# A change to a kernel

A Trainium2 kernel in raw Bass. Each change is traced through the code before it is run; then its result is given, and at the end why.

## The inputs

From the reference program:

~~~python
D_MODEL = 1024
BATCH = 1
SEQ = 512
DEPTH = 2
N_MIXERS = 2
N_POOL_LAYERS = (DEPTH + N_MIXERS - 1) // N_MIXERS
N_MLA_LAYERS = DEPTH // N_MIXERS
EXPAND = 2
POOL_WIDTH = EXPAND * D_MODEL
POOL_WINDOWS = (2, 4, 8, 16)
N_POOL_GROUPS = len(POOL_WINDOWS)
POOL_GROUP = POOL_WIDTH // N_POOL_GROUPS
N_HEADS = 16
QK_NOPE_DIM = 128
QK_ROPE_DIM = 64
QK_HEAD_DIM = QK_NOPE_DIM + QK_ROPE_DIM
V_HEAD_DIM = 128
Q_LORA_RANK = 384
KV_LORA_RANK = 256
MLA_WIDTH = N_HEADS * V_HEAD_DIM
MLA_IN_WIDTH = Q_LORA_RANK + KV_LORA_RANK + QK_ROPE_DIM + MLA_WIDTH
ROPE_THETA = 10000.0
Q_BLOCK = 128
EPS = 1e-6
DEPTH_2 = 1
CHUNK = 64
SGU_CHUNK = 128
HEAD_DIM = 64
D_ATTN = D_MODEL // 2
N_ATTN_HEADS = D_ATTN // HEAD_DIM
D_SGU = D_MODEL // 2
SGU_GROUP_DIM = 64
N_SGU_GROUPS = D_SGU // SGU_GROUP_DIM
D_MIX = D_ATTN + D_SGU
D_IN = 3 * D_ATTN + N_ATTN_HEADS + 2 * D_SGU
D_FF = -(-8 * D_MODEL // (3 * 256)) * 256
_drawn_inputs = setup_inputs
def setup_inputs(seed=0):
    out = dict(first_inputs(seed))
    for name, value in second_inputs(seed + 1).items():
        if name != "x":
            out[name + "_2"] = value
    return out
def setup_inputs(seed=0):
    import zlib
    import numpy as np
    out = dict(_drawn_inputs(seed))
    spreads = {}
    factors = {'pool_norm': 3.101,
     'pool_scale': 4.881,
     'mla_norm': 8.0,
     'mla_q_norm': 8.0,
     'mla_kv_norm': 8.0,
     'sgu_ln_g_2': 5.489,
     'sgu_ln_b_2': 32.084}
    for name, (base, spread) in spreads.items():
        noise = np.random.default_rng([zlib.crc32(name.encode()), seed]).standard_normal(out[name].shape)
        drawn = base * np.exp(spread * noise) if base else spread * noise
        out[name] = __import__('jax').numpy.asarray(drawn.astype(out[name].dtype))
    for name, factor in factors.items():
        out[name] = (out[name] * factor).astype(out[name].dtype)
    return out
~~~

## The kernel

This version passes the check below. Parts that the changes do not touch are left out, as marked.

~~~python
from contextlib import ExitStack
import numpy as np
import concourse.bass as bass
from concourse import mybir
P = 128
S = 512
NB = S // P
D = 1024
DC = D // P
POOL_W = 2048
WINDOWS = (2, 4, 8, 16)
PAD = max(WINDOWS)
PC = POOL_W // P
PG = PC // len(WINDOWS)
POOL_ORDER = [PG * (len(WINDOWS) - 1 - n % len(WINDOWS)) + n // len(WINDOWS) for n in range(PC)]
HEADS, NOPE, ROPE, VD = 16, 128, 64, 128
HALF = ROPE // 2
QC, KC = 384 // P, 256 // P
LC = QC + KC
MLA_SCALE = float(NOPE + ROPE) ** -0.5
GH = P // HALF
GROUPS = HEADS // GH
FOX_HEADS, FOX_D = 8, 64
# ... lines 24 to 33 left out
ZN = PC - 3
# ... lines 35 to 46 left out
COLUMNS = {name: sum(n for _, n in COLUMN_SIZES[:i]) for i, (name, _) in enumerate(COLUMN_SIZES)}
N_COLUMNS = sum(n for _, n in COLUMN_SIZES)
TILE_SIZES = (("pool_u", PC), ("pool_z", PC), ("pool_group", PC * PG // 8), ("pool_out", PC), ("mla_in", LC + 1 + ZN + 1),
              ("heads", 5 * GROUPS - 1), ("mla_late", PC - ZN), ("mla_out", PC), ("mix_qk", 9), ("mix_v", 4), ("mix_z", 8),
              ("mix_out", DC), ("ffn_up", 2 * FC), ("ffn_down", FC))
TILE = {name: sum(n for _, n in TILE_SIZES[:i]) for i, (name, _) in enumerate(TILE_SIZES)}
N_TILES = sum(n for _, n in TILE_SIZES)
RING = 4
RAW = 2
HALF_D = D // 2
AHEAD = RING - 1
GROUP_TILES = ((("k", 0), ("rope", 0), ("rope", 1)), (("k", 1), ("q", 0), ("q", 1)), (("k", 2), ("q", 2)),
               (("k", 3), ("q", 3)), tuple(("v", b) for b in range(NB)))
UNITS = [(kind, g, j) for g in range(GROUPS) for tile in GROUP_TILES for kind, j in tile]
UNIT = {u: i for i, u in enumerate(UNITS)}
# ... lines 62 to 67 stand in the diff
        if (kind, j) in tile:
            before = tile[:tile.index((kind, j))]
            return i, 0 if kind == "v" else sum(CHUNKS_OF[k] for k, _ in before)
EARLY = LC + 1 + ZN - 3
def group_tile(g, i):
    return TILE["mla_in"] + EARLY if (g, i) == (0, 0) else TILE["heads"] - 1 + len(GROUP_TILES) * g + i
def sweep(engine, n, tail=0, first=0):
    turn_1, turns = max(1, -(-first // RING)), (n - tail) // RING
    done = min(turn_1 * RING, n)
    for unit in range(first, done):
        yield 0, unit
    if turns > turn_1 + 1:
        with engine.Fori(turn_1, turns) as turn:
            for j in range(RING):
                yield turn, j
        done = turns * RING
    for unit in range(done, n):
        yield 0, unit
def starts(turn, j, n):
    return isinstance(turn, int) and j < n
class NormSemaphores:
    def __init__(self, sem, stage, before, chunks, common):
        self.before, self.chunks = before, chunks
        self.mean, self.prepared, self.inv, self.xg_hi, self.xg_lo = common
        self.x_ready = sem(f"{stage}_x_ready") if stage != "pool" else None
        self.squared = sem(f"{stage}_squared")
        self.summed = sem(f"{stage}_summed")
class HeadSemaphores:
    def __init__(self, sem, kind):
        self.scores = sem(f"{kind}_scores")
        self.peaks = sem(f"{kind}_peaks")
# ... lines 99 to 104 left out
def build(nc, x_in, stream, columns, counts_in, positions, rows_in, w_s, spill, xg_spill, out):
# ... lines 106 to 110 left out
    with ctx:
        def sem(name):
            return ctx.enter_context(nc.semaphore(name))
# ... lines 114 to 120 left out
        def plain(ap):
            return ap.bitcast(f32)
# ... lines 123 to 156 left out
        y_hi = place(48, "y_hi", [P, PC, S], f32r)
        y_lo = place(16, "y_lo", [P, PC, S], f32r)
# ... lines 159 to 161 left out
        cos, sin = place(154.5, "cos", [P, S]), place(156.5, "sin", [P, S])
# ... lines 163 to 175 left out
        turned_1, turned_2 = place(72, "turned_1", [P, S]), place(74, "turned_2", [P, S])
        rope_t, rope_2 = place(143, "rope_t", [P, S]), place(108, "rope_2", [P, S])
        turned_hi, turned_lo = (place(145 + 4 * i, f"turned_hl_{i}", [P, 2, S], f32r) for i in range(2))
# ... lines 179 to 207 left out
        bank = [ctx.enter_context(nc.psum_tensor(f"bank{b}", [P, S], f32)) for b in range(8)]
# ... lines 209 to 218 left out
        norm = {n: NormSemaphores(sem, n, before, DC * i, common)
                for i, (n, before) in enumerate((("pool", 0), ("mla", 1), ("mix", 2), ("ffn", 4)))}
# ... lines 221 to 227 left out
        y_hi_done, y_lo_done = sem("y_hi_done"), sem("y_lo_done")
        chunk_done = sem("chunk_done")
        pos_in, angle_ready, table_done = sem("pos_in"), sem("angle_ready"), sem("table_done")
        mla_evac, lat_squared, lat_summed = sem("mla_evac"), sem("lat_squared"), sem("lat_summed")
        lat_mean, lat_prepared, lat_inv = sem("lat_mean"), sem("lat_prepared"), sem("lat_inv")
        lat_ready, lat_hi_done, lat_lo_done = sem("lat_ready"), sem("lat_hi_done"), sem("lat_lo_done")
        rope_k_summed = sem("rope_k_summed")
        rope_k_ready, rope_k_hi_done, rope_k_lo_done = sem("rope_k_ready"), sem("rope_k_hi_done"), sem("rope_k_lo_done")
        mz_silu = sem("mz_silu")
        x_spilled, x_back = sem("x_spilled"), sem("x_back")
# ... lines 238 to 244 stand in the diff
        inv_t_sum, inv_t_ready = sem("inv_t_sum"), sem("inv_t_ready")
        v_summed, fv_hi_done, fv_lo_done = sem("v_summed"), sem("fv_hi_done"), sem("fv_lo_done")
        f_summed, gate_abs_ready, gate_log, log_f_ready = sem("f_summed"), sem("gate_abs_ready"), sem("gate_log"), sem("log_f_ready")
        c_summed, c_hi_done, c_ready = sem("c_summed"), sem("c_hi_done"), sem("c_ready")
        head_stacked = [sem(f"head_stacked_{i}") for i in range(2)]
# ... lines 250 to 264 left out
        def unit_tile(u):
            return group_tile(u[1], unit_place(u[0], u[2])[0])
        def ends_tile(u):
            return GROUP_TILES[unit_place(u[0], u[2])[0]][-1] == (u[0], u[2])
        def wait_unit(engine, u):
            if ends_tile(u):
                engine.wait_ge(tile_used, unit_tile(u) + 1)
            else:
                engine.wait_ge(unit_done, sum(not ends_tile(o) for o in UNITS[:UNIT[u] + 1]))
        def by_scalar(u):
            return u[0] == "rope" and u[1] > 0 and u[2] == 1
        def evacuated(u):
            return sum(not by_scalar(o) for o in UNITS[:UNIT[u] + 1])
        def hi_units(u):
            return sum(o[0] != "rope" for o in UNITS[:UNIT[u] + 1])
# ... lines 280 to 286 left out
        def _(sp):
# ... lines 288 to 291 left out
            def load(turn, j):
                if not starts(turn, j, RAW):
                    sp.wait_ge(tile_lo, turn * RING + (j - RAW + 1))
                    sp.dma_start(raw[:, j % RAW, :], stream[turn * RING + j]).then_inc(tile_loaded[j % RAW], 16)
            def rope_rows(g, part, halves):
                if part == 0:
                    sp.wait_ge(turned_hi_done, 2 * g + 2)
                else:
                    sp.wait_ge(turned_lo_done, 2 * g + 2)
                for i in halves:
                    source, at = (turned_hi, turned_lo)[part], HALF * (2 * part + i)
                    for h in range(GH):
                        sp.dma_start(plain(rope_q[at:at + HALF, g % 2, h, :]),
                                     plain(source[HALF * h:HALF * h + HALF, i, :])).then_inc(rope_q_in, 16)
            def reload(i):
                first, n = ZX_AT.index((i, 0)), ZX_PARTS[i][1]
# ... lines 308 to 320 stand in the diff
            for i in range(3):
                reload(i)
            load(0, TILE["heads"] + 5 * GROUPS + 1)
            sp.wait_ge(tile_used, group_tile(GROUPS - 1, GH) + 1)
            reload(3)
            def stack_head(h):
                pair, rows, slot = h // 2, slice(FOX_D * (h % 2), FOX_D * (h % 2 + 1)), plain(stacked[:, h % 2])
# ... lines 328 to 333 left out
                for at, which, source in ((0, 0, fq_hi), (FOX_D, 0, fq_lo), (0, 1, fq_hi), (0, 2, fk_hi), (FOX_D, 2, fk_hi),
                                          (0, 3, fk_lo)):
                    sp.dma_start(slot[at:at + FOX_D, which, :], plain(source[rows, pair, :])).then_inc(head_stacked[h % 2], 16)
                for at, which, part in ((FOX_D, 1, 0), (FOX_D + 2, 3, 2)):
                    sp.dma_start(slot[at:at + 2, which, :], plain(c_parts[h:h + 1, part:part + 2, :])).then_inc(head_stacked[h % 2], 16)
            for turn, j in sweep(sp, TILE["mix_z"] + 3, first=TILE["heads"] + 5 * GROUPS + 2):
                load(turn, j)
            for h in range(FOX_HEADS):
                load(0, TILE["mix_z"] + 3 + h)
                stack_head(h)
            load(0, TILE["mix_z"] + 3 + FOX_HEADS)
            sp.wait_ge(fox.scores, 3 * FOX_HEADS)
            sp.dma_start(x[:], spill).then_inc(x_back, 16)
            for turn, j in sweep(sp, N_TILES, first=TILE["mix_z"] + 4 + FOX_HEADS):
                load(turn, j)
# ... lines 349 to 352 left out
        def _(pool):
# ... lines 354 to 360 left out
                               pattern=[[-1, P]], channel_multiplier=1).then_inc(patterns, 1)
            pool.affine_select(out=upper[:], in_=upper[:], compare_op=ALU.is_ge, fill=0.0, base=0,
                               pattern=[[1, P]], channel_multiplier=-1).then_inc(patterns, 1)
            def low_tiles(n, first=0):
                for turn, j in sweep(pool, n, first=first):
# ... lines 366 to 374 stand in the diff
                for k in chunks:
                    pool.wait_ge(y_hi_done, PC + k + 1)
                    pool.tensor_tensor(y_lo[:, k, :], z[:, k, :], plain(y_hi[:, k, :]), ALU.subtract).then_inc(y_lo_done, 1)
            for step, blocks in enumerate(((0, 1), (2, 3), (0, 1), (2, 3))):
                n = TILE["mix_z"] + 8 + min(step, 2)
                if n > first:
                    low_tiles(n, first=first)
                    first = n
                for b in blocks:
                    if step < 2:
# ... lines 385 to 389 left out
                        pool.tensor_tensor(zv[:, b, :], zv[:, b, :], ln_b[:], ALU.add).then_inc(zvn_ready, 1)
                    else:
                        pool.wait_ge(zvn_hi_done, b + 1)
                        pool.tensor_tensor(zvn_lo[:, b, :], zv[:, b, :], plain(zvn_hi[:, b, :]), ALU.subtract).then_inc(zvn_lo_done, 1)
            low_tiles(N_TILES, first=first)
        @block.scalar
        def _(act):
            own = [0]
            def settle(instruction):
                own[0] += 1
                instruction.then_inc(asteps, 1)
                act.wait_ge(asteps, own[0])
            def split_tile(stage, turn, j):
# ... lines 403 to 409 left out
            def norm_in_chunk(n, k, xg, sq, sqsum, gain):
                act.wait_ge(n.x_ready, k + 1)
# ... lines 412 to 415 left out
            def norm_root(n):
                act.wait_ge(n.prepared, n.before + 1)
# ... lines 418 to 441 left out
            for n in range(PC):
                split_tile("pool_z", 0, n)
                if n in (6, 9):
                    i = (n - 6) // 3
                    act.wait_ge(angle_ready, i + 1)
                    act.activation((sin, cos)[i][:], reduced[:], ACT.Sin).then_inc(table_done, 1)
# ... lines 448 to 456 left out
            def y_high(k, before=0):
                act.wait_ge(mla.out if before else y_ready, k + 1)
                act.activation(y_hi[:, k, :], z[:, k, :], ACT.Copy).then_inc(y_hi_done, 1)
            def out_stage(stage, norm_chunk, first=0):
                for k in range(first, PC):
                    split_tile(stage, 0, k)
# ... lines 463 to 472 left out
            out_stage("pool_out", lambda k: norm_in_chunk(norm["mla"], k, mla_xg_hi, mla_sq, mla_sqsum, lambda c: col("mla_norm", c)))
            def unit_high(u):
# ... lines 475 to 480 left out
                act.activation(target[:, j, :], bank[UNIT_BANK[UNIT[u]]][:], ACT.Copy).then_inc(unit_hi, 1)
            def prepare_tile(g, i):
                for n, (kind, k) in enumerate(GROUP_TILES[i]):
                    if kind != "rope":
                        unit_high((kind, g, k))
                    elif by_scalar((kind, g, k)):
                        wait_unit(act, (kind, g, k))
# ... lines 488 to 494 stand in the diff
            def prepare(g, j):
                for i in (j,) if j < GH - 1 else (j, GH):
                    prepare_tile(g, i)
            def turn_split(g):
                act.wait_ge(turned, 2 * g + 2)
                if g:
                    act.wait_ge(rope_q_in, 256 * g)
                for i, t in enumerate((turned_1, turned_2)):
                    act.activation(turned_hi[:, i, :], t[:], ACT.Copy).then_inc(turned_hi_done, 1)
            act.dma_start(spill, x[:]).then_inc(x_spilled, 16)
            for u in range(LC + 1 + ZN):
# ... lines 506 to 508 left out
                if u == 0:
                    norm_root(norm["mla"])
                if u == 1:
                    act.wait_ge(norm["mla"].xg_lo, norm["mla"].chunks + DC)
                    for i, part in enumerate((mla_xg_hi, mla_xg_lo)):
                        act.dma_start(xg_spill[:, :, i, :], plain(part[:])).then_inc(zx_spilled, 16)
                if 1 <= u <= LC:
                    act.wait_ge(mla_evac, u)
                    act.activation(lat_sq[:, u - 1, :], lat[:, u - 1, :], ACT.Square).then_inc(lat_squared, 1)
                if u == LC + 1:
# ... lines 519 to 527 left out
                if u > LC + 1:
                    n = u - LC - 2
                    act.wait_ge(mla_evac, LC + 1 + n + 1)
# ... lines 531 to 533 left out
            act.wait_ge(mla_evac, LC + 1 + ZN)
            act.activation(z[:, ZN - 1, :], z[:, ZN - 1, :], ACT.Silu).then_inc(mz_silu, 1)
            def exps(s, h, target):
                for b in range(NB):
                    act.wait_ge(s.peaks, 3 * h + SCORE_BANK[b] + 1)
# ... lines 539 to 544 left out
            def normalise_last(h, target, before=0):
                b = NB - 1
                act.wait_ge(sum_inverted, before + h + 1)
# ... lines 548 to 558 left out
            exps(mla, 0, prob)
            normalise_last(0, prob)
            prepare_tile(0, GH)
            for h in range(HEADS):
                g, j = h // GH + 1, h % GH
                transposed_high(mla, h, prob_t_hi)
                if h + 1 < HEADS:
# ... lines 566 to 573 stand in the diff
                else:
                    split_tile("mla_out", 0, 0)
                if h > 12:
                    n = h - 13 + ZN
                    act.wait_ge(mla_evac, LC + 1 + n + 1)
# ... lines 579 to 585 stand in the diff
            for k in range(14, PC):
                y_high(k, PC)
            n = norm["mix"]
            def mix_norm_chunk(k):
                act.wait_ge(n.x_ready, k + 1)
# ... lines 591 to 596 left out
            out_stage("mla_out", mix_norm_chunk, first=1)
# ... lines 598 to 601 left out
            for u in range(9):
                split_tile("mix_qk", 0, u)
                if u == 0:
                    act.wait_ge(n.prepared, n.before + 1)
                    act.activation(inv_1[:], mean_sq[:], ACT.Sqrt).then_inc(n.inv, 1)
                    act.wait_ge(n.prepared, n.before + 2)
                    act.activation(inv[:], mean_sq[:], ACT.Sqrt).then_inc(n.inv, 1)
                elif u != 5:
# ... lines 610 to 738 left out
        def _(dve):
            own = [0]
            def settle(instruction):
                own[0] += 1
                instruction.then_inc(steps, 1)
                dve.wait_ge(steps, own[0])
            def low_chunk(n, k, xg_hi, xg_lo, gain):
                dve.wait_ge(n.xg_hi, n.chunks + k + 1)
                dve.scalar_tensor_tensor(xg_lo[:, k, :], x[:, k, :], gain(k), plain(xg_hi[:, k, :]),
                                         ALU.mult, ALU.subtract).then_inc(n.xg_lo, 1)
            def sum_chunk(n, k, pairs):
                if k:
# ... lines 751 to 753 left out
                    for total, square in pairs:
                        dve.tensor_tensor(total, total, square(k), ALU.add).then_inc(n.summed, 1)
            def norm_chunk(n, k, xg_hi, xg_lo, gain, pairs):
                low_chunk(n, k, xg_hi, xg_lo, gain)
                sum_chunk(n, k, pairs)
            def norm_mean(n, b, source_scale=1.0 / D):
                dve.wait_ge(n.mean, n.before + 1)
                settle(dve.tensor_scalar(mean_sq[:], b[:], source_scale, EPS, ALU.mult, ALU.add))
# ... lines 762 to 768 stand in the diff
                    if k < DC:
                        take_bank(stage, n, k)
                    if k:
                        norm_chunk(n, k - 1, xg_hi, xg_lo, gain, [(sqsum[:], lambda c: sq[:, c % 2, :])])
            def rope_angles(i):
                if i == 0:
                    dve.wait_ge(pos_in, 16)
                    settle(dve.tensor_copy(angle[:], pos_i[:]))
                    settle(dve.tensor_scalar(angle[:], angle[:], col("inv_freq"), None, ALU.mult))
                settle(dve.tensor_scalar(turns_of[:], angle[:], 1.0 / TWO_PI, (0.0, 0.25)[i], ALU.mult, ALU.add))
                settle(dve.tensor_scalar(turns_of[:], turns_of[:], ROUNDER, None, ALU.add))
                settle(dve.tensor_scalar(turns_of[:], turns_of[:], ROUNDER, None, ALU.subtract))
                if i:
                    dve.wait_ge(table_done, 1)
                settle(dve.scalar_tensor_tensor(reduced[:], turns_of[:], -TWO_PI_PARTS[0], angle[:], ALU.mult, ALU.add))
                for part in TWO_PI_PARTS[1:]:
                    settle(dve.scalar_tensor_tensor(reduced[:], turns_of[:], -part, reduced[:], ALU.mult, ALU.add))
                if i:
                    settle(dve.tensor_scalar(reduced[:], reduced[:], TWO_PI / 4, None, ALU.add))
# ... lines 788 to 790 left out
            for i in range(2):
                dve.tensor_tensor(fold[:, ROPE * i:ROPE * (i + 1)], ident[:, 0:ROPE], ident[:, ROPE:P], ALU.add).then_inc(made, 1)
# ... lines 793 to 804 left out
            dve.wait_ge(n.inv, n.before + 1)
            def pooled_low(c):
                dve.wait_ge(pooled_hi_done, PC)
                dve.tensor_tensor(pooled_lo[:, c, :], pooled[:, c, :], plain(pooled_hi[:, c, :]),
                                  ALU.subtract).then_inc(pooled_lo_done, 1)
            for c in range(PC):
# ... lines 811 to 826 left out
                dve.tensor_tensor(dst[:, 0:edge], other[:, 0:edge], u[:, PAD:PAD + edge], ALU.subtract).then_inc(pooled_ready, 1)
# ... lines 828 to 833 left out
            def y_low(c):
                dve.wait_ge(y_hi_done, c + 1)
                dve.tensor_tensor(y_lo[:, c, :], z[:, c, :], plain(y_hi[:, c, :]), ALU.subtract).then_inc(y_lo_done, 1)
# ... lines 837 to 847 left out
            residual("pool_out", "mla", mla_xg_hi, mla_xg_lo, mla_sq, mla_sqsum, lambda k: col("mla_norm", k))
            norm_mean(norm["mla"], bank[MEAN_BANK])
            dve.wait_ge(norm["mla"].inv, norm["mla"].before + 1)
            def unit_low(u):
                kind, g, j = u
                hi, lo = {"k": (k_hi, k_lo), "q": (q_hi, q_lo), "v": (v_hi, v_lo)}[kind]
                dve.wait_ge(unit_hi, hi_units(u))
# ... lines 855 to 866 stand in the diff
                        dve.wait_ge(turned_hi_done, 2 * g)
                    settle(dve.tensor_tensor(turned_1[:], source, cos[:], ALU.mult))
                    dve.tensor_tensor(turned_2[:], source, sin[:], ALU.mult).then_inc(unit_evac, 1)
                else:
# ... lines 871 to 882 stand in the diff
                    dve.wait_ge(turned_hi_done, 2 * g + i + 1)
                    dve.tensor_tensor(turned_lo[:, i, :], t[:], plain(turned_hi[:, i, :]), ALU.subtract).then_inc(turned_lo_done, 1)
            def prepare_tile(g, i):
                for kind, k in GROUP_TILES[i]:
                    if kind == "rope":
                        turn_half(g, k)
                    else:
                        unit_low((kind, g, k))
            for u in range(LC + 1 + ZN):
# ... lines 892 to 894 left out
                source = bank[u % 4][:]
                if u < LC:
                    dve.tensor_tensor(lat[:, u, :], source, inv[:], ALU.mult).then_inc(mla_evac, 1)
                elif u == LC:
                    dve.wait_ge(table_done, 2)
                    dve.tensor_tensor(rope_a[0:ROPE, :], bank[u % 4][0:ROPE, :], cos[0:ROPE, :], ALU.mult)
                    dve.scalar_tensor_tensor(rope_a[ROPE:P, :], bank[u % 4][ROPE:P, :], col("rope_sign")[ROPE:P, :],
                                             sin[ROPE:P, :], ALU.mult, ALU.mult).then_inc(mla_evac, 1)
                    dve.wait_ge(mla_evac, LC + 1)
                    dve.tensor_tensor(rope_a[:], rope_a[:], inv[:], ALU.mult).then_inc(rope_k_ready, 1)
                    for i, (first, last) in enumerate(((0, QC), (QC, LC))):
                        dve.wait_ge(lat_squared, last)
                        for c in range(first + 1, last):
                            t = dve.tensor_tensor(lat_sqsum[:, i, :], lat_sq[:, c, :],
                                                  lat_sq[:, first, :] if c == first + 1 else lat_sqsum[:, i, :], ALU.add)
# ... lines 910 to 913 left out
                else:
                    dve.tensor_tensor(z[:, u - LC - 1, :], source, inv[:], ALU.mult).then_inc(mla_evac, 1)
# ... lines 916 to 920 left out
                if u == LC + 2:
# ... lines 922 to 926 left out
                    dve.tensor_tensor(rope_k_lo[:], bank[5][:], plain(rope_k_hi[:]), ALU.subtract).then_inc(rope_k_lo_done, 1)
                if u == LC + 4:
                    for c in range(LC):
                        dve.wait_ge(lat_hi_done, c + 1)
                        dve.tensor_tensor(lat_lo[:, c, :], lat[:, c, :], plain(lat_hi[:, c, :]), ALU.subtract).then_inc(lat_lo_done, 1)
                if u == EARLY:
                    turned_low(0)
            def peaks(s, h, scale, banks):
                for i in banks:
                    blocks = ((0, 1), (2,), (3,))[i]
                    dve.wait_ge(s.scores, 3 * h + i + 1)
                    if h >= 2:
                        dve.wait_ge(s.exped, NB * (h - 1))
                    for b in blocks:
                        target = bank[i][:, SCORE_AT[b]:SCORE_AT[b] + P * (b + 1)]
                        t = dve.tensor_tensor_reduce(out=target, in0=target, in1=mask[:, S - P * (b + 1):], scale=-scale, scalar=LARGEST,
                                                     op0=ALU.add, op1=ALU.min, accum_out=neg_peak[:, h % 2, b:b + 1])
                    t.then_inc(s.peaks, 1)
            def normalise(s, h, prob, before=0):
                dve.wait_ge(s.exped, NB * (h + 1))
                dve.reciprocal(inv_sum[:, h % 2, :], row_sum[:, h % 2, :]).then_inc(sum_inverted, 1)
                dve.wait_ge(sum_inverted, before + h + 1)
# ... lines 949 to 951 left out
            def transposed_low(s, h, hi, lo, blocks):
                for b in blocks:
                    dve.wait_ge(s.prob_t_hi, NB * h + b + 1)
                    dve.tensor_tensor(lo[:, COLUMN[b]:COLUMN[b + 1]], bank[3 + b % 2][:, 0:S - P * b],
                                      plain(hi[:, COLUMN[b]:COLUMN[b + 1]]), ALU.subtract).then_inc(s.prob_t_lo, 1)
            def prepare(g, j):
                if j == 0:
                    unit_low(("k", g, 0))
                    turn_half(g, 0)
# ... lines 961 to 964 left out
                prepare_tile(0, j)
            peaks(mla, 0, MLA_SCALE, (0, 1, 2))
            normalise(mla, 0, prob)
            prepare_tile(0, GH)
            for h in range(HEADS):
# ... lines 970 to 993 stand in the diff
            for k in range(DC + 1):
                if k < DC:
                    take_bank("mla_out", n, k)
                if k:
                    norm_chunk(n, k - 1, mix_xg_hi, mix_xg_lo, lambda c: gain12[:, c:c + 1], pairs)
            dve.wait_ge(n.mean, n.before + 1)
            settle(dve.tensor_scalar(mean_sq[:], bank[6][:], 1.0 / D, EPS, ALU.mult, ALU.add))
            dve.reciprocal(mean_sq[:], mean_sq[:]).then_inc(n.prepared, 1)
            dve.wait_ge(n.inv, n.before + 1)
            dve.wait_ge(n.mean, n.before + 2)
            settle(dve.tensor_tensor(mean_sq[:], bank[7][:], inv_1[:], ALU.mult))
            settle(dve.tensor_tensor(mean_sq[:], mean_sq[:], inv_1[:], ALU.mult))
            settle(dve.tensor_scalar(mean_sq[:], mean_sq[:], 1.0 / D, EPS, ALU.mult, ALU.add))
            dve.reciprocal(mean_sq[:], mean_sq[:]).then_inc(n.prepared, 1)
            dve.wait_ge(n.inv, n.before + 2)
            dve.tensor_tensor(inv[:], inv[:], inv_1[:], ALU.mult).then_inc(inv_both, 1)
            dve.wait_ge(inv_both, 1)
            def qk_low(u):
                hi, lo = (fq_hi, fq_lo) if u < 4 else (fk_hi, fk_lo)
                dve.wait_ge(qk_hi, u + 1)
                dve.tensor_tensor(lo[:, u % 4, :], qk_t[:, u % 2, :], plain(hi[:, u % 4, :]), ALU.subtract).then_inc(qk_lo, 1)
            for u in range(9):
# ... lines 1016 to 1043 left out
                if u == 7:
                    dve.wait_ge(gate_log, 1)
                    dve.tensor_tensor(log_f[:], gate[:], gate_abs[:], ALU.subtract).then_inc(log_f_ready, 1)
# ... lines 1047 to 1050 left out
            dve.tensor_scalar(c_parts[:, 2:4, :], plain(c_parts[:, 0:2, :]), -1.0, None, ALU.mult).then_inc(c_ready, 1)
# ... lines 1052 to 1056 left out
            dve.tensor_tensor(ws_lo[:], ws_raw[:], plain(ws_hi[:]), ALU.subtract).then_inc(ws_lo_done, 1)
            dve.wait_ge(inv_t_ready, 1)
            for b in range(NB):
                dve.wait_ge(fv_hi_done, b + 1)
                dve.scalar_tensor_tensor(fv_lo[:, b, :], bank[b][:], inv_t[:, b:b + 1], plain(fv_hi[:, b, :]),
                                         ALU.mult, ALU.subtract).then_inc(fv_lo_done, 1)
            def attn_low(pair):
                dve.wait_ge(attn_hi_done, pair + 1)
                dve.scalar_tensor_tensor(attn_lo[:, pair, :], attn[:, pair, :], col("out_norm", pair), plain(attn_hi[:, pair, :]),
                                         ALU.mult, ALU.subtract).then_inc(attn_lo_done, 1)
            def gate_groups(groups):
                dve.wait_ge(z_gelu, 2)
                for g in groups:
# ... lines 1070 to 1072 left out
                    dve.scalar_tensor_tensor(mine, bank[6 + g // 2 % 2][:, at:at + NB * SGU_D].rearrange("p (b d) -> p b d", b=NB),
                                             col("b_s", g), mine, ALU.add, ALU.mult).then_inc(sgu_gated, 1)
            peaks(fox, 0, 1.0, (0, 1, 2))
            normalise(fox, 0, f_prob, HEADS)
            for h in range(FOX_HEADS):
# ... lines 1078 to 1097 left out
                if h == 4:
                    dve.wait_ge(ln_rstd, 1)
                    for b in range(NB):
                        dve.tensor_scalar(zv[:, b, :], zv[:, b, :], moments[:, b, 0:1], rstd[:, b:b + 1],
                                          ALU.subtract, ALU.mult).then_inc(ln_centred, 1)
# ... lines 1103 to 1121 left out
            for c in range(SC):
                dve.wait_ge(sgu_hi_done, c + 1)
                dve.scalar_tensor_tensor(sgu_lo[:, c, :], bank[6 + c % 2][:], col("out_norm", AC + c), plain(sgu_hi[:, c, :]),
                                         ALU.mult, ALU.subtract).then_inc(sgu_lo_done, 1)
# ... lines 1126 to 1128 left out
            for k in range(DC + 1):
                if k < DC:
# ... lines 1131 to 1134 left out
                    dve.tensor_tensor(x[:, k, :], t, x[:, k, :], ALU.add).then_inc(n.x_ready, 1)
# ... lines 1136 to 1139 left out
            dve.wait_ge(norm["ffn"].inv, norm["ffn"].before + 1)
            def act_low(turn, n):
                index = turn * 2 + n
                dve.wait_ge(act_hi_done, index + 1)
                dve.tensor_tensor(act_lo[:, index, :], up[:, n % 2, :], plain(act_hi[:, index, :]), ALU.subtract).then_inc(act_lo_done, 1)
# ... lines 1145 to 1167 left out
            for b in range(NB):
# ... lines 1169 to 1171 left out
                dve.tensor_scalar(fin_inv[:, b:b + 1], fin_sq[:, b, 0:1], fin_sq[:, b, 1:2], D * EPS, ALU.add,
                                  ALU.add).then_inc(fin_summed, 1)
# ... lines 1174 to 1177 left out
        def _(pe):
            def three(target, a_hi, a_lo, b_hi, b_lo, start, stop):
                pe.matmul(target, a_hi, b_hi, start=start, stop=False)
                pe.matmul(target, a_hi, b_lo, start=False, stop=False)
                return pe.matmul(target, a_lo, b_hi, start=False, stop=stop)
            def wblock(t, i, width=P):
                return w_hi[:, t % RING, width * i:width * (i + 1)], w_lo[:, t % RING, width * i:width * (i + 1)]
            def wait_tile(turn, t):
                pe.wait_ge(tile_lo, turn * RING + (t + 1))
            def projection(stage, turn, j, b, xg_hi, xg_lo, first=None):
                t = TILE[stage] + j
                wait_tile(turn, t)
                for k in range(DC):
                    if first is not None:
                        pe.wait_ge(first.xg_lo, first.chunks + k + 1)
                    last = three(b[:], *wblock(t, k), xg_hi[:, k, :], xg_lo[:, k, :], k == 0, k == DC - 1)
                last.then_inc(tile_used, 1)
# ... lines 1195 to 1210 stand in the diff
                    pe.wait_ge(in_evac, turn * RING + (j - 3))
                projection("pool_u", turn, j, bank[j % 4], pool_xg_hi, pool_xg_lo, n if starts(turn, j, 1) else None)
                if starts(turn, j, 2) and j == 1:
                    pe.wait_ge(made, 1)
                    mean(n.summed, DC - 1, pool_sqsum[:], bank[MEAN_BANK], n.mean)
            for turn, j in sweep(pe, PC):
                pe.wait_ge(in_evac, turn * RING + (PC + j - 3))
                projection("pool_z", turn, j, bank[j % 4], pool_xg_hi, pool_xg_lo)
            for i in range(PC * PG // 8):
# ... lines 1220 to 1223 left out
                for half in range(2):
# ... lines 1225 to 1229 left out
                    for k in range(PG):
                        last = three(bank[c % 4][:], *wblock(t, PG * half + k), pooled_hi[:, PG * group + k, :],
                                     pooled_lo[:, PG * group + k, :], k == 0, k == PG - 1)
                    last.then_inc(tile_used if half else half_tile, 1)
            out_product("pool_out", 0)
            def unit(u):
                kind, g, j = u
                i = UNIT[u]
                before = [n for n in range(i) if UNIT_BANK[n] == UNIT_BANK[i]]
                if before and by_scalar(UNITS[before[-1]]):
                    pe.wait_ge(rope_copied, UNITS[before[-1]][1])
                elif before:
                    pe.wait_ge(unit_evac, evacuated(UNITS[before[-1]]))
                elif i == 4:
                    pe.wait_ge(mla_evac, LC + 1 + ZN)
# ... lines 1245 to 1252 left out
                else:
                    first, chunks, base = QC if kind == "k" else 0, CHUNKS_OF[kind], unit_place(kind, j)[1]
# ... lines 1255 to 1263 left out
            for u in range(LC + 1 + ZN):
                if u < 4:
                    pe.wait_ge(n.x_ready, u + 5)
                else:
                    pe.wait_ge(mla_evac, u - 3)
                if u == EARLY:
                    pe.wait_ge(lat_lo_done, LC)
# ... lines 1271 to 1280 left out
            def scores_mla(h, blocks):
                g, j = divmod(h, GH)
                pe.wait_ge(unit_evac, evacuated(("q", g, j if h else GH - 1)))
                if j == 0:
                    pe.wait_ge(rope_q_in, 256 * (g + 1))
                for b in blocks:
                    i, at, n = SCORE_BANK[b], SCORE_AT[b], P * (b + 1)
                    if h and b != 1:
                        pe.wait_ge(mla.exped, NB * (h - 1) + (2, 3, 4)[i])
                    target = bank[i][:, at:at + n]
                    a = slice(P * b, P * (b + 1))
                    three(target, q_hi[:, j, a], q_lo[:, j, a], k_hi[:, j, 0:n], k_lo[:, j, 0:n], True, False)
                    pe.matmul(target, rope_q[:, g % 2, j, a], rope_k_hi[:, 0:n], start=False, stop=False)
                    last = pe.matmul(target, rope_q[:, g % 2, j, a], rope_k_lo[:, 0:n], start=False, stop=True)
                    if b:
                        last.then_inc(mla.scores, 1)
# ... lines 1297 to 1305 left out
            def weigh_mla(h):
                if h:
                    pe.wait_ge(mla.out, h)
                j = h % GH
                pe.wait_ge(unit_evac, evacuated(("v", h // GH, NB - 1)))
                for b in range(NB):
                    pe.wait_ge(mla.prob_t_lo, NB * h + b + 1)
                    a = slice(VD * j, VD * (j + 1))
                    r = slice(COLUMN[b], COLUMN[b + 1])
                    last = three(bank[5][:, P * b:S], v_hi[:, b, a], v_lo[:, b, a], prob_t_hi[:, r], prob_t_lo[:, r],
                                 b == 0, b == NB - 1)
                last.then_inc(mla.weighted, 1)
# ... lines 1318 to 1320 left out
            def late_gate(n):
# ... lines 1322 to 1324 left out
                if n < 2:
                    pe.wait_ge(unit_evac, evacuated(UNITS[-2 + n]))
                else:
                    pe.wait_ge(mla_evac, LC + 1 + ZN + 1)
                for k in range(DC):
                    i, c = ZX_AT[k]
                    last = three(bank[6 + n % 2][:], *wblock(t, k), zx[i][:, c, 0, :], zx[i][:, c, 1, :], k == 0, k == DC - 1)
                last.then_inc(tile_used, 1)
            for j in range(1, GH):
                prepare_tile(0, j)
            scores_mla(0, range(NB))
# ... lines 1336 to 1351 stand in the diff
                    pe.wait_ge(f_ready, 1)
                elif u >= 4:
                    pe.wait_ge(qk_ready, u - 3)
                else:
                    pe.wait_ge(n.x_ready, u + 5)
# ... lines 1357 to 1414 left out
            def scores_fox(h, banks):
                slot, tail = stacked[:, h % 2], FOX_D + 4
                pe.wait_ge(head_stacked[h % 2], 8 * 16 * (h // 2 + 1))
                for i in banks:
                    blocks = ((0, 1), (2,), (3,))[i]
# ... lines 1420 to 1457 left out
            for first in (0, 4):
                for n in range(first, first + 4):
                    t = TILE["mix_out"] + n
                    wait_tile(0, t)
                    if first:
                        pe.wait_ge(norm["ffn"].x_ready, n - 3)
# ... lines 1464 to 1487 left out
            for turn, j in sweep(pe, 2 * FC):
                if starts(turn, j, 4):
                    pe.wait_ge(n.x_ready, j + 5)
# ... lines 1491 to 1517 left out
def kernel(x, positions, pool_norm, pool_w_in, pool_w_group, pool_scale, pool_w_out, mla_norm, mla_w_in,
# ... lines 1519 to 1545 left out
    for name, w in (("pool_out", pool_w_out), ("mla_out", mla_w_out)):
        chunks = w.shape[0] // P
# ... lines 1548 to 1619 left out
~~~

## The check

Each version is built for the chip and then run in the instruction-level simulator with its race detector on. The run must end, and the outputs must be finite and agree with the reference within bounds. A version can fail by a data race, a semaphore race, a deadlock, NaN or inf, wrong values, a read of memory that it has not written, or a refusal by the build. The simulator fills memory that was never written with NaN and refuses most reads of bytes that still belong to an earlier tile.

## Change 1, to the kernel above

~~~diff
--- before.py
+++ after.py
@@ -62,6 +62,7 @@
 UNIT_BANK = [(4 + i) % 8 for i in range(10)] + [6, 7, 5, 6] + [6 + i % 2 for i in range(14, len(UNITS))]
 CHUNKS_OF = {"k": KC, "q": QC, "rope": QC}
 ZX_PARTS = ((108, 3), (143, 3), (72, 1), (64, 1))
+OUT_BANK = {"pool_out": 4, "mla_out": 7}
 ZX_AT = [(i, c) for i, (_, n) in enumerate(ZX_PARTS) for c in range(n)]
 def unit_place(kind, j):
     for i, tile in enumerate(GROUP_TILES):
@@ -238,7 +239,7 @@
         zx_spilled, zx_back = sem("zx_spilled"), sem("zx_back")
         unit_done, unit_hi, unit_evac = sem("unit_done"), sem("unit_hi"), sem("unit_evac")
         turned, turned_hi_done, turned_lo_done, rope_q_in = sem("turned"), sem("turned_hi_done"), sem("turned_lo_done"), sem("rope_q_in")
-        rope_copied = sem("rope_copied")
+        rope_copied, turn_steps, y_last_done = sem("rope_copied"), sem("turn_steps"), sem("y_last_done")
         mla, fox = HeadSemaphores(sem, "mla_head"), HeadSemaphores(sem, "fox_head")
         probs, sum_inverted = sem("head_probs"), sem("sum_inverted")
         qk_ready, qk_hi, qk_lo = sem("qk_ready"), sem("qk_hi"), sem("qk_lo")
@@ -308,13 +309,12 @@
                 sp.dma_start(plain(zx[i][:]), xg_spill[:, first:first + n, :, :]).then_inc(zx_back, 16)
             for turn, j in sweep(sp, TILE["heads"]):
                 load(turn, j)
-            for i in range(5 * GROUPS):
+            for i in range(5 * GROUPS + 1):
                 load(0, TILE["heads"] + i)
                 if i < 4:
                     rope_rows(0, i // 2, (i % 2,))
-                elif i >= 8 and (i - 3) % 5 < 2:
-                    rope_rows((i - 3) // 5, (i - 3) % 5, (0, 1))
-            load(0, TILE["heads"] + 5 * GROUPS)
+                elif i >= 9 and (i - 4) % 5 < 2:
+                    rope_rows((i - 4) // 5, (i - 4) % 5, (0, 1))
             sp.wait_ge(mla.scores, 3 * 12)
             sp.wait_ge(zx_spilled, 32)
             sp.wait_ge(rope_q_in, 256 * GROUPS)
@@ -366,9 +366,25 @@
                     pool.wait_ge(tile_hi, turn * RING + (j + 1))
                     pool.tensor_tensor(w_lo[:, j % RING, :], raw[:, j % RAW, :], plain(w_hi[:, j % RING, :]),
                                        ALU.subtract).then_inc(tile_lo, 1)
-            low_tiles(TILE["mla_out"] + 1)
+            def turn_rows(g):
+                pool.wait_ge(unit_evac, evacuated(("rope", g, 0)))
+                pool.wait_ge(rope_copied, g)
+                for i, (t, table, op) in enumerate(((turned_1, sin, ALU.subtract), (turned_2, cos, ALU.add))):
+                    pool.tensor_tensor(rope_t[:], rope_2[:], table[:], ALU.mult).then_inc(turn_steps, 1)
+                    pool.wait_ge(turn_steps, 2 * g - 1 + i)
+                    pool.tensor_tensor(t[:], t[:], rope_t[:], op).then_inc(turned, 1)
+                    pool.wait_ge(turned, 2 * g + i + 1)
+                for i, t in enumerate((turned_1, turned_2)):
+                    pool.wait_ge(turned_hi_done, 2 * g + i + 1)
+                    pool.tensor_tensor(turned_lo[:, i, :], t[:], plain(turned_hi[:, i, :]), ALU.subtract).then_inc(turned_lo_done, 1)
+            first = 0
+            for g in range(1, GROUPS):
+                low_tiles(group_tile(g, 0) + AHEAD + 1, first=first)
+                first = group_tile(g, 0) + AHEAD + 1
+                turn_rows(g)
+            low_tiles(TILE["mla_out"] + 1, first=first)
             first = TILE["mla_out"] + 1
-            for n, chunks in enumerate((range(0, 4), range(4, 8), range(8, 10), range(10, PC))):
+            for n, chunks in enumerate((range(0, 4), range(4, 6), range(6, 10), ())):
                 if n:
                     low_tiles(first + 1, first=first)
                     first += 1
@@ -488,7 +504,9 @@
                         if g > 1:
                             act.wait_ge(turned, 2 * g)
                         act.activation(rope_2[:], bank[UNIT_BANK[UNIT[(kind, g, k)]]][:], ACT.Copy).then_inc(rope_copied, 1)
-                    if n == 0:
+                    if g and i == 1 and n == 0:
+                        turn_split(g)
+                    if n == (1 if g and i == 1 else 0):
                         t = group_tile(g, i)
                         stage = "mla_in" if t < TILE["heads"] else "heads"
                         split_tile(stage, 0, t - TILE[stage])
@@ -566,8 +584,6 @@
                     exps(mla, h + 1, prob)
                     normalise_last(h + 1, prob)
                 if g < GROUPS:
-                    if j == 2:
-                        turn_split(g)
                     prepare(g, j)
                 elif h < HEADS - 1:
                     split_tile("mla_late", 0, h - 12)
@@ -579,7 +595,7 @@
                     act.activation(z[:, n, :], z[:, n, :], ACT.Silu).then_inc(mz_silu, 1)
                     if h + 2 < HEADS:
                         settle(act.activation(inv_sum[:, h % 2, 0:1], ones[:, 0:1], ACT.Exp))
-                for k in {12: range(0, 4), 13: range(4, 8), 15: range(8, 14)}.get(h, ()):
+                for k in {12: range(0, 4), 13: range(4, 6), 14: range(6, 10), 15: range(10, 14)}.get(h, ()):
                     y_high(k, PC)
             act.wait_ge(mla.weighted, HEADS)
             act.dma_start(x[:], spill).then_inc(x_back, 16)
@@ -762,7 +778,7 @@
                 dve.reciprocal(mean_sq[:], mean_sq[:]).then_inc(n.prepared, 1)
             def take_bank(stage, n, k):
                 dve.wait_ge(tile_used, TILE[stage] + 2 * (k + 1))
-                dve.tensor_tensor(x[:, k, :], bank[(k + 4) % 8][:], x[:, k, :], ALU.add).then_inc(n.x_ready, 1)
+                dve.tensor_tensor(x[:, k, :], bank[(k + OUT_BANK[stage]) % 8][:], x[:, k, :], ALU.add).then_inc(n.x_ready, 1)
             def residual(stage, name, xg_hi, xg_lo, sq, sqsum, gain):
                 n = norm[name]
                 for k in range(DC + 1):
@@ -855,12 +871,8 @@
                 dve.tensor_tensor(lo[:, j, :], bank[UNIT_BANK[UNIT[u]]][:], plain(hi[:, j, :]), ALU.subtract).then_inc(unit_evac, 1)
             def turn_half(g, j):
                 u = ("rope", g, j)
-                if by_scalar(u):
-                    source = rope_2[:]
-                    dve.wait_ge(rope_copied, g)
-                else:
-                    source = bank[UNIT_BANK[UNIT[u]]][:]
-                    wait_unit(dve, u)
+                source = bank[UNIT_BANK[UNIT[u]]][:]
+                wait_unit(dve, u)
                 if j == 0:
                     if g:
                         dve.wait_ge(turned_lo_done, 2 * g)
@@ -871,12 +883,8 @@
                     settle(dve.tensor_tensor(rope_t[:], source, sin[:], ALU.mult))
                     dve.tensor_tensor(turned_1[:], turned_1[:], rope_t[:], ALU.subtract).then_inc(turned, 1)
                     dve.wait_ge(turned, 2 * g + 1)
-                    last = dve.tensor_tensor(rope_t[:], source, cos[:], ALU.mult)
-                    if by_scalar(u):
-                        settle(last)
-                    else:
-                        last.then_inc(unit_evac, 1)
-                        dve.wait_ge(unit_evac, evacuated(u))
+                    dve.tensor_tensor(rope_t[:], source, cos[:], ALU.mult).then_inc(unit_evac, 1)
+                    dve.wait_ge(unit_evac, evacuated(u))
                     dve.tensor_tensor(turned_2[:], turned_2[:], rope_t[:], ALU.add).then_inc(turned, 1)
             def turned_low(g):
                 for i, t in enumerate((turned_1, turned_2)):
@@ -970,24 +978,23 @@
                 g, j = h // GH + 1, h % GH
                 transposed_low(mla, h, prob_t_hi, prob_t_lo, (0, 1))
                 if h + 1 < HEADS:
-                    peaks(mla, h + 1, MLA_SCALE, (0,))
+                    peaks(mla, h + 1, MLA_SCALE, (0, 1))
                 transposed_low(mla, h, prob_t_hi, prob_t_lo, (2, 3))
                 if h + 1 < HEADS:
-                    peaks(mla, h + 1, MLA_SCALE, (1, 2))
+                    peaks(mla, h + 1, MLA_SCALE, (2,))
                     normalise(mla, h + 1, prob)
-                if g < GROUPS and j == 2:
-                    turn_half(g, 1)
                 dve.wait_ge(mla.weighted, h + 1)
                 dve.wait_ge(mz_silu, h + 1)
                 dve.tensor_tensor(z[:, h, :], bank[5][:], z[:, h, :], ALU.mult).then_inc(mla.out, 1)
                 if g < GROUPS:
                     prepare(g, j)
-                    if j == 2:
-                        turned_low(g)
                 elif h < HEADS - 1:
                     n = h - 12
                     dve.wait_ge(tile_used, TILE["mla_late"] + n + 1)
                     dve.tensor_tensor(z[:, ZN + n, :], bank[6 + n % 2][:], inv[:], ALU.mult).then_inc(mla_evac, 1)
+            for k in range(10, PC):
+                dve.wait_ge(y_hi_done, PC + k + 1)
+                dve.tensor_tensor(y_lo[:, k, :], z[:, k, :], plain(y_hi[:, k, :]), ALU.subtract).then_inc(y_last_done, 1)
             n = norm["mix"]
             dve.wait_ge(x_back, 16)
             pairs = [(mix_sqsum[:, i, :], lambda c, i=i: mix_sq[:, c % 2, i, :]) for i in range(2)]
@@ -1195,16 +1202,21 @@
             def mean(sem_in, value, total, b, sem_out):
                 pe.wait_ge(sem_in, value)
                 pe.matmul(b[:], ones[:], total, start=True, stop=True).then_inc(sem_out, 1)
-            def out_product(stage, before):
-                for turn, j in sweep(pe, PC, tail=PC):
-                    t = TILE[stage] + j
-                    wait_tile(turn, t)
-                    for i in range(8):
-                        k = 8 * (j % 2) + i
-                        if j < 2:
-                            pe.wait_ge(y_lo_done, before + k + 1)
-                        last = three(bank[(j // 2 + 4) % 8][:], *wblock(t, i), y_hi[:, k, :], y_lo[:, k, :], k == 0, k == PC - 1)
+            def out_tile(stage, j, before, part):
+                t = TILE[stage] + j
+                wait_tile(0, t)
+                for i in part:
+                    k = 8 * (j % 2) + i
+                    if j < 2 and before and k >= 10:
+                        pe.wait_ge(y_last_done, k - 9)
+                    elif j < 2:
+                        pe.wait_ge(y_lo_done, before + k + 1)
+                    last = three(bank[(j // 2 + OUT_BANK[stage]) % 8][:], *wblock(t, i), y_hi[:, k, :], y_lo[:, k, :], k == 0, k == PC - 1)
+                if part[-1] == 7:
                     last.then_inc(tile_used, 1)
+            def out_product(stage, before, first=0):
+                for j in range(first, PC):
+                    out_tile(stage, j, before, range(8))
             n = norm["pool"]
             for turn, j in sweep(pe, PC):
                 if not starts(turn, j, 4):
@@ -1336,16 +1348,19 @@
             prepare_tile(0, GH)
             for h in range(HEADS):
                 g, j = h // GH + 1, h % GH
-                for blocks in ((0, 1), (2, 3)):
+                for blocks, behind in (((0, 1), (0, 1, 2)), ((2, 3), (3,))):
                     transposes(mla, h, prob, probs, NB * (h + 1), blocks)
                     if h + 1 < HEADS:
-                        scores_mla(h + 1, blocks)
+                        scores_mla(h + 1, behind)
+                    else:
+                        pe.wait_ge(mla_evac, LC + 1 + ZN + 2)
+                        out_tile("mla_out", 0, PC, range(4) if blocks[0] == 0 else range(4, 8))
                 weigh_mla(h)
                 if g < GROUPS:
                     prepare(g, j)
                 elif h < HEADS - 1:
                     late_gate(h - 12)
-            out_product("mla_out", PC)
+            out_product("mla_out", PC, 1)
             n = norm["mix"]
             for u in range(9):
                 if u == 8:
~~~

### Trace

1. The diff in order.
- `OUT_BANK`: the mla_out product starts at bank 7, pool_out stays at 4.
- New semaphores `turn_steps` and `y_last_done`.
- SP: `rope_rows` for g >= 1 moves one load later, and the loop gains trip 20.
- Pool: new `turn_rows(g)` on rope_t, rope_2, sin, cos, turned_1/2, turned_lo. y_lo chunks become 0-3, 4-5, 6-9, none.
- ACT: `turn_split(g)` moves into `prepare_tile(g, 1)`, and that tile's split follows its second unit. y_hi chunks become 12: 0-3, 13: 4-5, 14: 6-9, 15: 10-13.
- DVE: `take_bank` follows OUT_BANK. The second rope half and `turned_low` leave for g >= 1. Peaks are grouped (0,1),(2). y_lo 10-15 come at the end.
- PE: `out_tile`; scores grouped (0,1,2),(3); mla_out tile 0 runs inside h = 15.

2. SP trips. `i >= 9 and (i - 4) % 5 < 2` gives i = 9, 10 (g=1), 14, 15 (g=2), 19, 20 (g=3), parts 0 and 1. The last trip replaces the removed `load(0, TILE["heads"] + 5 * GROUPS)`. Each group has 2·2·4 DMAs of 16 = 256, so `256 * GROUPS` = 1024 is still reached.

3. Does the Pool block in a cycle? For g=1, `low_tiles(group_tile(1,0) + AHEAD + 1)` covers tiles up to heads+7. The body of `split_tile` is left out; AHEAD and the slot count suggest that it splits tile t+3. ACT's split at n = 0 of tile (1,0), heads+4, then gives heads+7, before the `rope_copied` instruction. Tile heads+8 is split after `turn_split(1)`, which needs only `turned` 4. SP stops at i=9, having loaded heads+9. No cycle. For g=3 the pattern is the same: group tile heads+14, lows up to heads+17, SP held at 19.

4. Are the counts of `turn_rows` right? g=1: `turn_steps` waits 1, 2; `turned` 3, 4; `turned_hi_done` 3, 4. g=3: steps 5, 6; turned 7, 8. They fit the increments. The Pool waits on its own semaphore between dependent instructions, as the Trainium skill (GPSIMD Engine Reference) asks for reads across cores. Here a wait stands between each write and its read anyway.

5. Does anyone overwrite its operands? turned_1/2 are written by DVE ahead of `unit_evac` for rope 0. rope_2 is rewritten by ACT only after `turned` 2g. DVE's next group waits `turned_lo_done` 2g and `turned_hi_done` 2g. DVE's g=0 increments of turned and turned_lo_done precede its rope (1,0) evacuation, so the two incrementers are ordered. ACT rewrites turned_hi after `rope_q_in` 256g, and the Pool's turned_lo follows through `turned_hi_done`. All operands are SBUF, legal for the Pool. zx reloads at 72, 108 and 143 wait for `rope_q_in` 1024, which follows turned_lo_done 8. Closed.

6. Peaks and scores. Block 2 goes to bank 1 before transposes (2,3) in banks 3 and 4; it waits `exped` 4(h-1)+3 of the preceding head, already produced before probabilities. DVE's earlier bank 1 peak has its score issued before those transposes. No circular wait.

7. mla_out banks: k=0..7 take 7, 0, 1, 2, 3, 4, 5, 6. Tile 0 in h=15 waits `mla_evac` LC+1+ZN+2, so late gate 1 in bank 7 is evacuated. Banks 0 to 5 are touched after `weigh_mla(15)`. `take_bank` uses the same formula. The first mix_qk products wait x_ready 5 to 8, by when bank u's value (k=u+1) is taken, if they use bank u; their bank line is left out.

8. y_lo coverage: Pool chunks 0-9, DVE 10-15. PE waits `y_last_done` k-9 = 1..6 for k=10..15, or `PC + k + 1` otherwise. For tile 0 at h=15 it needs chunks 0-7. ACT makes 6 and 7 at h=14, independent of `weigh_mla(15)`. No deadlock.

9. What lies under the y_hi chunks that moved earlier? `y_hi = place(48, ..., [P, PC, S], f32r)`: 512·4 = 2 KiB per chunk, chunk k at 48+2k KiB. Chunks 8 and 9 occupy 64 to 68 KiB. `ZX_PARTS` has `(64, 1)`: zx[3], one chunk of 2·512·4 = 4 KiB, at 64 to 68 KiB. `ZX_AT[7]` = (3, 0), so every `late_gate` reads zx[3] at k=7. Chunks 12 and 13 at 72 to 76 KiB lie on zx[2] likewise.

10. Is the last reader of zx[3] finished when ACT writes chunk 8? The last reader is `late_gate(2)`, issued by PE at h=14 after `weigh_mla(14)`. ACT at h=14 performs `split_tile("mla_late", 0, 2)`, then has n = 14-13+ZN = ZN+1 and waits `mla_evac` LC+1+ZN+2. That is the evacuation of late gate 1, which DVE performs at h=13. Then come y_high(6..9), whose `mla.out` waits are only 7 to 10. The evacuation of late gate 2 is `mla_evac` LC+1+ZN+3, waited for at h=15 only.

11. Does another wait close it? Splitting ahead by three on a ring of four needs the slot of mla_late+1, used by gate 1. `exps(mla, 15)` waits for peaks of head 15, whose scores PE issues before `weigh_mla(14)` and `late_gate(2)`. The settle under `h + 2 < HEADS` is absent at h=14. The replaced schedule held 8-13 until h=15, behind the wait for late gate 2; the new map retains that for 10-13 but not for 8 and 9. The visible lines give no edge from `late_gate(2)` to y_high(8).

12. Can both really be in flight? PE must wait for `prob_t_lo` of head 14, run the weighing, then 24 matmuls, with zx[3] in the last three. ACT meanwhile runs exps(15), normalise_last(15), one split, one Silu, y_high(6) and y_high(7) before writing 64 KiB. The engines are independent per the Trainium skill (Architecture), so only a semaphore could separate them. If the write lands first, gate 14's... more exactly z[ZN+2]'s gate also takes wrong operands.

13. Weighing: the rope move, counts, banks and tile order close. The write of y_hi 8 and 9 over zx[3] against the reads of `late_gate(2)` is unordered on every schedule, and the detector should meet it before any output comparison. The forecast is a data race in SBUF.

Verdict before the run: it fails with a data race (chance of passing: 6 in 100).

### Result

The version read memory that it had not written, or went out of bounds.

~~~text
RuntimeError: Attempt to read data for sbuf tensor zx_3 (id: 115) accessed memory that's potentially conflicting with
  - y_hi (line 121, 
~~~

## Trying a fix

Steps 9 to 11 found it. The message's `zx_3` is the 4 KiB chunk at 64 KiB that `late_gate(2)` reads; its conflicting `y_hi` bytes are chunks 8 and 9. Both must return to h = 15, behind `mla_evac` LC+1+ZN+3; 6 and 7 may stay at h = 14.

~~~diff
--- before.py
+++ after.py
@@ -596,5 +596,5 @@
                     if h + 2 < HEADS:
                         settle(act.activation(inv_sum[:, h % 2, 0:1], ones[:, 0:1], ACT.Exp))
-                for k in {12: range(0, 4), 13: range(4, 6), 14: range(6, 10), 15: range(10, 14)}.get(h, ()):
+                for k in {12: range(0, 4), 13: range(4, 6), 14: range(6, 8), 15: range(8, 14)}.get(h, ()):
                     y_high(k, PC)
             act.wait_ge(mla.weighted, HEADS)
~~~

Chunks 8 and 9 now follow the evacuation of late gate 2, hence its reads of `zx_3`. Chunk order and totals stay. Tile 0 at h = 15 needs only chunks 0 to 7. The Pool waits for 8 and 9 before the low part of mla_out+3; the load that ACT's likely split of that tile needs asks only for mla_out+1, so no cycle appears. A hidden fault in the rope move remains possible. Chance of passing: 85 in 100.

The patched version passed the check.

The run confirms that y_hi chunks 8 and 9 at h = 15 end the conflict; it was not made on a chip. The patch cures the fault and gives up those two chunks' head start, and so the Pool's. Its "Both must return to h = 15" is too strong: a wait at h = 14 for `mla_evac` LC+1+ZN+3 before `y_high(8)` would order them too. The forecast's "likely split" rests on left-out lines. No other printed place needs mending.

## Why change 1 failed

Bytes placed under two names have one owner at a time: the new name's first write to those bytes has to follow their last read under the old name, here the end of `late_gate(2)`. Until the change, ACT's wait at h = 15 supplied that order, since DVE evacuates this gate only after `tile_used`. A chip could be harmed too: by the Trainium skill's architecture page the engines synchronise only through semaphores, so the gate could multiply the wrong data.

The trace in hindsight. The forecast of a data race was wrong, though steps 9 to 12 found the real overlap, the reader and the missing edge. Step 13 went wrong: "the detector should meet it before any output comparison. The forecast is a data race in SBUF." It compared the race report only with an output comparison and never with the memory check. The two accesses use different names placed on the same bytes, and the check's text says that the simulator "refuses most reads of bytes that still belong to an earlier tile". Step 12 had already set ACT's path (exps, normalise_last, a split, a Silu and two y_high) against PE's weighing and 24 matmuls. That favours the write landing first, so that the later read under the old name is refused.

Step 3 says that `turn_split(1)` "needs only `turned` 4", which is false: it also waits for `rope_q_in` 256. That is harmless, since SP issues those group 0 copies in trips 0 to 3, before it stops at i = 9.

The patched version passed with the rope move, the bank shift and the early tile 0 all in place, which agrees with the steps that closed them.

To carry over. When a write is moved earlier onto bytes placed under another name, find the last reader under the old name and the wait that orders it. If nothing does and the write is likely to come first, this simulator may refuse the read, as it did here, rather than report a race.
